# A change to a kernel

A Trainium2 kernel in Tile. Each change is traced through the code before it is run; then its result is given, and at the end why.

## The inputs

From the reference program:

~~~python
D_MODEL = 1024
BATCH = 1
SEQ = 256
DEPTH = 2
NORM_EPS = 1e-6
N_MOD = 6
Q_BLOCK = 128
NEG_INF = -1e30
SSD_HEADS = 16
SSD_HEAD_DIM = 64
SSD_INNER = SSD_HEADS * SSD_HEAD_DIM
SSD_STATE = 128
SSD_GROUPS = 2
SSD_CONV = 4
SSD_CONV_CH = SSD_INNER + 2 * SSD_GROUPS * SSD_STATE
SSD_CHUNK = 128
MLA_HEADS = 8
MLA_Q_RANK = 384
MLA_KV_RANK = 256
MLA_NOPE = 64
MLA_ROPE = 32
MLA_V = 64
ROPE_THETA = 10000.0
GLA_HEADS = 4
GLA_DK = 128
GLA_DV = 256
GLA_GATE_RANK = 16
GLA_GATE_NORM = 16.0
GLA_CHUNK = 64
NSA_HEADS = 8
NSA_GROUPS = 2
NSA_HEAD_DIM = 64
NSA_CMP_BLOCK = 32
NSA_CMP_STRIDE = 16
NSA_CMP_HIDDEN = 256
NSA_SEL_BLOCK = 64
NSA_N_SEL = 16
NSA_WINDOW = 512
NSA_FORCE = 1e4
FFN_HIDDEN = -(-8 * D_MODEL // (3 * 256)) * 256
L0_SIZES = (SSD_INNER, SSD_CONV_CH, SSD_HEADS, MLA_Q_RANK, MLA_KV_RANK, MLA_ROPE)
L0_IN = sum(L0_SIZES)
L0_CAT = SSD_INNER + MLA_HEADS * MLA_V
L1_IN = sum(L1_SIZES)
L1_CAT = GLA_HEADS * GLA_DV + NSA_HEADS * NSA_HEAD_DIM
DEPTH_2 = 1
def setup_inputs(seed=0):
    out = dict(first_inputs(seed))
    for name, value in second_inputs(seed + 1).items():
        if name != "x":
            out[name + "_2"] = value
    return out
def setup_inputs(seed=0):
    import zlib
    import numpy as np
    out = dict(_drawn_inputs(seed))
    spreads = {}
    factors = {'l0_conv_b': 5.803,
     'l0_d_skip': 2.888,
     'l0_q_a_norm_g': 8.0,
     'l0_kv_a_norm_g': 3.098,
     'l1_ada_b': 2.788,
     'l1_b_gk': 8.0,
     'l1_cmp_pos': 3.804,
     'norm_mix_g_2': 8.0,
     'gmlp_norm_g_2': 8.0,
     'norm_xa_g_2': 8.0,
     'norm_mem_g_2': 8.0,
     'norm_ffn_g_2': 47.104,
     'final_g_2': 32.277}
    for name, (base, spread) in spreads.items():
        noise = np.random.default_rng([zlib.crc32(name.encode()), seed]).standard_normal(out[name].shape)
        drawn = base * np.exp(spread * noise) if base else spread * noise
        out[name] = jnp.asarray(drawn.astype(out[name].dtype))
    for name, factor in factors.items():
        out[name] = (out[name] * factor).astype(out[name].dtype)
    return out
~~~

## The kernel

This version passes the check below. Parts that the changes do not touch are left out, as marked.

~~~python
import contextlib
import math
import numpy as np
import concourse.bass as bass
import concourse.tile as tile
from concourse import mybir
F32 = mybir.dt.float32
F32R = mybir.dt.float32r
B06 = mybir.dt.bfloat16
F16 = mybir.dt.float16
I32 = mybir.dt.int32
U32 = mybir.dt.uint32
# ... lines 13 to 157 left out
def tile_kernel(tc, A, out, tap=None, stop=None):
    nc = tc.nc
    V, S, G, PE = nc.vector, nc.scalar, nc.gpsimd, nc.tensor
# ... lines 161 to 163 left out
    with contextlib.ExitStack() as ctx:
# ... lines 165 to 264 left out
        def tail(acc, parts, post, between=None):
            turns = []
            for tb in range(2):
# ... lines 268 to 270 left out
                turns.append(post(acc[tb], tb))
# ... lines 272 to 276 left out
        def lin_k(src, pool, chunks, post, turn, pre, keep=3, begun=None):
# ... lines 278 to 280 left out
            for k, get in enumerate(chunks):
# ... lines 282 to 292 left out
                else:
                    parts.append((a, w))
# ... lines 295 to 307 left out
        V.tensor_scalar(ident, it, 0.0, None, op0=ALU.is_equal)
# ... lines 309 to 316 left out
        def rms_steps(groups, n, out, eng=None):
            ng = len(groups)
            ps = ps_at([128, 2, ng], name="ss")
# ... lines 320 to 340 left out
            for g in range(ng):
# ... lines 342 to 346 left out
                out.append(o)
        def rsqrt(r, ss, scale):
            v, y, a = r[:, 0], r[:, 1], r[:, 2]
            V.tensor_scalar(v, ss, scale, EPS, op0=ALU.mult, op1=ALU.add)
# ... lines 351 to 387 left out
        def rows(cols):
            gr = early.tile([128, 2, 512], F32, name="gr", tag="gr", bufs=1)
            for half in range(2):
                p = ps_at([128, 4, 128], name="gr")
                for c in range(4):
                    d = pools.hp.tile([128, 128], F32, name="dg", tag="dg", bufs=3)
                    V.tensor_scalar(d, ident, cols[:, 4 * half + c:4 * half + c + 1], None, op0=ALU.mult)
                    PE.matmul(p[:, c], ones, d, start=True, stop=True)
                S.activation(gr[:, half], p.rearrange("p a b -> p (a b)"), AF.Copy)
            return gr
# ... lines 398 to 474 left out
        der = [cst.tile([128, 32], F32, name=f"der{l}") for l in range(2)]
        def ada(l, parts, js=range(8), wpool=None, bufs=2, raw_=False):
            for part in parts:
# ... lines 478 to 492 left out
                if d:
                    V.scalar_tensor_tensor(der[l][:, 8 * d[0]:8 * d[0] + 8], mod[l][:, s], d[2], vec(d[1]),
                                           op0=ALU.add, op1=ALU.mult)
        def pipe(jobs, lag=1):
            wait = []
            for front, back in jobs:
                r = front()
                wait.append((back, r))
# ... lines 501 to 514 left out
        def attend(ap, heads, full=False, first=True, last=True, gate=None, held=None, wait=False):
            w, m = 512 if full else 384, len(heads)
            rng = [(0, 256), (256, 512)] if full else [(0, 128), (128, 384)]
            def front():
                ss = [ps_at([128, w], name="sc") for _ in heads]
                nm = ap.tile([128, 4, m], F32, name="nm", tag="nm", bufs=4)
                for qb, (a, e) in enumerate(rng):
                    for s, (q, k, _, _, bias) in zip(ss, heads):
                        PE.matmul(s[:, a:e], q[:, qb * 128:qb * 128 + 128], k if full or qb else k[:, :128],
                                  start=qb == 0, stop=full, skip_group_check=True)
                if not full:
                    for s, (_, _, _, _, bias) in zip(ss, heads):
# ... lines 527 to 529 left out
                for i, s in enumerate(ss):
                    for qb, (a, e) in enumerate(rng):
                        V.tensor_reduce(nm[:, qb, i:i + 1], s[:, a:e], AX.X, ALU.max, negate=True)
                for i, s in enumerate(ss):
# ... lines 534 to 537 left out
                if gate is not None:
                    V.tensor_tensor(nm[:, 0:2], nm[:, 0:2], gate, op=ALU.mult)
# ... lines 540 to 543 left out
            def back(Ps):
                mats = []
                for P, (_, _, v, o, _) in zip(Ps, heads):
# ... lines 547 to 557 left out
                    mats.append([one, two])
# ... lines 559 to 575 left out
        def layer0():
            with contextlib.ExitStack() as ctx0:
# ... lines 578 to 615 left out
                def scale(k):
# ... lines 617 to 619 left out
                    V.scalar_tensor_tensor(der[0][:, k:k + 1], mod[0][:, j], 1.0, vec("mix_pre0", k),
# ... lines 621 to 634 left out
                for k in range(8):
                    b = mod[0][:, k:k + 1]
                    S.activation(xn[:, k], xn[:, k], AF.Copy, scale=der[0][:, k:k + 1])
# ... lines 638 to 647 left out
                zs = P0.tile([128, 8, T], F32, name="zs")
# ... lines 649 to 777 left out
                def keys(c):
                    if not wk:
                        wk.append(wload(A["wkvb"][0]))
# ... lines 781 to 786 left out
                def vlin():
                    lin_a(A["wkvb"], 1, kn, 2, 2, 512, lambda tb, ps: S.activation(v[:, tb], ps, AF.Copy))
                qs, ks = (4, 5, 6, 6), (4, 5, 6, 7)
                for c in range(8):
                    lin_b(A["w0"], 5 + c, 1, h, 8, 8, 1, lambda _, ps: conv(c, ps))
                    for j in range(2):
                        if c in ((0, 1, 2), (1, 2, 3))[j]:
                            next(steps[j], None)
                    if c > 0:
                        to_xd(c - 1)
                    for u in [i for i in range(4) if qs[i] == c]:
                        lin_b(A["wqb"], u, 1, qn, 3, 3, 2, lambda e, ps: evq(2 * u + e, ps), bank=ps_lo)
                    for u in [i for i in range(4) if ks[i] == c]:
                        keys(u)
                    if c == 7:
                        vlin()
                    fill(1, Q0)
                to_xd(7)
                for u in [i for i in range(4) if ks[i] == 8]:
                    keys(u)
                Q.close()
                W0 = ctx0.enter_context(tpool(name="l0w", bufs=2))
                y = xbc
                py = {}
                def ssm_norm(g):
                    out = []
                    yield from rms_steps([[y[:, 4 * g + i:4 * g + i + 2] for i in (0, 2)]], 512, out, V if g else None)
                    for k in range(4 * g, 4 * g + 4):
                        V.scalar_tensor_tensor(y[:, k], y[:, k], vec("ssm_g", k), out[0], op0=ALU.mult, op1=ALU.mult)
                ssm = [ssm_norm(g) for g in range(2)]
                hs, hm = [], []
                def silu(g):
                    S.activation(zs[:, 4 * g:4 * g + 4], zs[:, 4 * g:4 * g + 4], AF.Silu)
                def ssd_head(hh):
                    c, e, g = hh // 2, hh % 2, hh // 8
                    if e == 0:
                        py[c] = lazy(lambda: ps_lo([128, T], name="py"))
                    def front():
                        p = ps_at([128, 384], name="seg")
                        L = W0.tile([128, 2, 128], F32, name="Lm", tag="Lm", bufs=4)
                        for tb in range(2):
                            S.activation(L[:, tb], strict, AF.Copy, scale=dtt[:, 1, tb, hh:hh + 1])
                        PE.matmul(p[:, 0:256], L[:, 0], UO, start=True, stop=False)
                        PE.matmul(p[:, 128:256], dtt[:, 1, 1, hh:hh + 1].to_broadcast([128, 128]), UO[:, :128],
                                  start=False, stop=True)
                        PE.matmul(p[:, 256:384], L[:, 1], UO[:, :128], start=True, stop=True)
                        E = W0.tile([128, 384], F32, name="E", tag="E", bufs=5)
                        S.activation(E, p, AF.Exp)
                        mark = V.tensor_tensor(E, E, ST[:, g], op=ALU.mult)
                        with tc.issue_after(mark.ins):
                            fill(2 if hh % 2 else 1, W0)
                            if e == 0:
                                lin_b(A["w0"], 18 + c, 1, h, 8, 8, 1, lambda _, ps: S.activation(zs[:, c], ps, AF.Copy))
                        if hh == 9:
                            silu(0)
                        return E
                    def back(E):
                        o = lambda: py[c]()[e * 64:e * 64 + 64]
                        side_by_side(hs, [
                            lambda: PE.matmul(o(), xd[:, 0, hh * 64:hh * 64 + 64], E[:, :256], start=True, stop=False,
                                              skip_group_check=True),
                            lambda: PE.matmul(o()[:, 128:], xd[:, 1, hh * 64:hh * 64 + 64], E[:, 256:], start=False,
                                              stop=True, skip_group_check=True)], e == 0)
                        if e:
                            V.scalar_tensor_tensor(y[:, c], xbc[:, c], vec("dskip", c), py[c](),
                                                   op0=ALU.mult, op1=ALU.add)
                            if c == 4:
                                V.tensor_tensor(y[:, 0:4], y[:, 0:4], zs[:, 0:4], op=ALU.mult)
                        if hh in (10, 11, 12):
                            next(ssm[0], None)
                    return front, back
                po = {}
                def mla_head(hh):
                    c, e = hh // 2, hh % 2
                    if e == 0:
                        po[c] = lazy(lambda: ps_lo([128, T], name="po"))
                    job = attend(W0, [(q[:, hh], kT[:, hh], [v[:, b, hh * 64:hh * 64 + 64] for b in range(2)],
                                       lambda: po[c]()[e * 64:e * 64 + 64], cb)], held=hm, wait=e == 0)
                    if e:
                        job = after(job, lambda: S.activation(om[:, c], po[c](), AF.Copy))
# ... lines 867 to 882 stand in the diff
                gr = grs[0]
                n = raw(early, der[0][:, 16:24], mod[0][:, 24:32])
                pt = P0.tile([128, 2, 2, 512], F32, name="pt", tag="xd", bufs=1)
                lin_k(lambda k: A["wo0"][ks_[k]], W0, [lambda i=i: part(i) for i in range(12)],
                      lambda y, tb: postnorm(y, gr, tb, n, pt), None,
                      lambda: ahead(A["wf0"][0, 0], A["wf0"][0, 1]))
                n.norms()
            nx_.append(n)
            tap("x1", x)
        mvd = ctx.enter_context(tpool(name="mvd", bufs=1, space=bass.MemoryType.DRAM)).tile(
            [128, 2, 512], F32, name="mvd")
        def ffn(l):
            with tpool(name=f"ffn{l}", bufs=2) as F:
                n = nx_.pop()
                h = n.h
                acc = accs()
                def unit(j):
                    def front():
                        bank = ps_at if j == 1 else ps_mm
                        pg, pu = bank([128, T + 2]), bank([128, T + 2])
                        for u, ps in enumerate((pg, pu)):
                            w = wload(A[f"wf{l}"][j, u])
                            mm3s(ps, [(sl(w, k), sl(h, k)) for k in range(8)], True, True)
                        g = F.tile([128, T], F32, name="g", tag="g", bufs=3)
                        up = F.tile([128, T], F32, name="up", tag="up", bufs=2)
                        bg = F.tile([128, 1], F32, name="bg", tag="bg", bufs=3)
                        V.tensor_tensor(g, pg[:, :T], n.r, op=ALU.mult)
                        V.tensor_copy(bg, pg[:, T:T + 1])
                        S.activation(g, g, AF.Silu, bias=bg)
                        V.tensor_tensor(up, pu[:, :T], n.r, op=ALU.mult)
                        V.scalar_tensor_tensor(g, up, pu[:, T:T + 1], g, op0=ALU.add, op1=ALU.mult)
                        a = pair(F, [128, T], "a", bufs=4)
                        mark = split(a, g)
                        with tc.issue_after(mark):
                            if l == 1 and j < 8:
                                ada(1, (5,), (j,), F)
                            if l == 0:
                                for i in range(min(36, 36 * j // 21), min(36, 36 * (j + 1) // 21)):
                                    ada(*((0, (5,)) if i < 8 else (1, (i // 8 - 1,))), (i % 8,), F)
                        return a
                    return front
                keep = 3
                parts = []
                m = raw(F, vec("norm_mem"), ps=lambda tb: ps_at)
                for j in range(22):
                    a = unit(j)()
                    if j in (7, 9):
                        tb = (7, 9).index(j)
                        mt = F.tile([128, 1, 1024], F32, name="mt", tag="mt", bufs=2)
                        nc.sync.dma_start(mt, A["mem"][:, tb:tb + 1])
                        m.turn(tb, halves(mt, 0))
                        norm(halves(mt, 0), m.tok[:, tb:tb + 1])
                    if j == 12:
                        m.spread()
                    if j == 14:
                        gr = rows(der[l][:, 24:32])
                    if j > 0:
                        parts[-1] += (wload(A[f"wd{l}"][j - 1]),)
                        if j <= 22 - keep:
                            both(acc, *parts.pop(), j == 1, False)
                    parts.append((a,))
                parts[-1] += (wload(A[f"wd{l}"][21]),)
                ahead(*[A["xv"][i] if l == 0 else A["xk"][i] for i in range(2)])
                pt = F.tile([128, 2, 2, 512], F32, name="pt", tag="pt", bufs=1)
                n = raw(early, *((der[1][:, 0:8], mod[1][:, 0:8]) if l == 0 else (vec("norm_mix"),)))
                if l == 1:
                    kv_["pool"] = opened("kvm", side="right")
                if l == 0:
                    mt = F.tile([128, 2, 512], F32, name="mvt", tag="mvt", bufs=1)
                    pss = lazy(lambda: [ps_mm([128, 512]) for _ in range(2)])
                else:
                    mt = kv_["k"] = kv_["pool"].pool.tile([128, 4, T], F32, name="mk_")
                def memory(i):
                    if l == 1:
                        return lin_b(A["xk"], i, 1, m.h, 8, 8, 1,
                                     lambda _, ps: V.tensor_tensor(mt[:, i], ps, m.r, op=ALU.mult))
                    w = wload(A["xv"][i])
                    for tb in range(2):
                        for k in range(2):
                            mm3(pss()[tb], sl(m.h, 2 * i + k, slice(tb * 128, tb * 128 + 128)), sl(w, k),
# ... lines 963 to 967 left out
                units = iter(range(4))
# ... lines 969 to 977 left out
            nx_.append(n)
            tap(f"x{2 + 2 * l}", x)
        def layer1():
            with contextlib.ExitStack() as ctx1:
# ... lines 982 to 1196 left out
                def heads(i, br, po):
                    R = [slice(64 * g, 64 * g + 64) for g in range(2)]
                    job = attend(W1, [(nq[R[g], i], ks[R[g], br],
                                       [vsw[:, b, 128 * br + 64 * g:128 * br + 64 * g + 64] for b in range(2)],
                                       lambda g=g: po()[R[g]], ab[:, 4 * g + i]) for g in range(2)],
                                 gate=gb[:, 1 + br, i::4].rearrange("p g q -> p q g"), first=br == 0, last=False)
# ... lines 1203 to 1210 left out
                def gla(hh):
                    if hh % 2 == 0:
                        yg["ss"] = W1.tile([128, 4, 4], F32, name="gss", tag="gss", bufs=2)
# ... lines 1214 to 1220 left out
                    for tb in range(2):
                        sq = pools.hp.tile([128, 512], F32, name="sq", tag="sq", bufs=pools.nq[0])
                        e = 2 * (hh % 2) + tb
                        S.activation(sq[:, :256], p[:, tb], AF.Square, accum_out=yg["ss"][:, 3, e:e + 1])
                def gla_norm(hh):
                    ss = yg["ss"]
                    rsqrt(ss, ss[:, 3], 1.0 / 256)
                    for i in range(2):
                        p = yg[hh + i]
                        t = yg[hh + i] = W1.tile([128, 2, 256], F32, name="yg", tag="yg", bufs=2)
                        for tb in range(2):
                            S.activation(t[:, tb], p[:, tb], AF.Copy, scale=ss[:, 1, 2 * i + tb:2 * i + tb + 1])
# ... lines 1233 to 1239 left out
                moves = iter(range(36, 48))
                def unit(c):
                    if c >= 4:
                        i = next(moves, None)
# ... lines 1244 to 1249 left out
                units = iter(range(16))
                merge(0, gq, gk)
                jobs = []
                for i in range(8):
                    jobs.append(level(i))
                    if i % 2 == 0:
                        po = lazy(lambda: ps_lo([128, T], name="pno"))
                    jobs.append(heads(i // 2, i % 2, po))
                    for _ in range((0, 1, 1, 1, 1, 1, 1, 1)[i]):
                        jobs.append((lambda: unit(next(units)), lambda _: None))
                pipe(jobs, 2)
                tap("AT", AT)
                for f in '01a.w.x.23.c.y.z...':
                    if f == ".":
                        unit(next(units))
# ... lines 1265 to 1275 left out
                gr = rows(der[1][:, 8:16])
                n = raw(early, der[1][:, 16:24], mod[1][:, 24:32])
# ... lines 1278 to 1283 left out
            nx_.append(n)
            tap("x3", x)
        def mix2():
            with contextlib.ExitStack() as ctx2:
# ... lines 1288 to 1328 left out
                rest = iter(range(12, 16))
# ... lines 1330 to 1333 left out
                jobs = []
                for c in range(4):
# ... lines 1336 to 1339 left out
                    jobs.append(after(job, lambda po=po, c=c: split(sl(oa, c), po())))
                    jobs.append((lambda: extra(1), lambda _: None))
                pipe(jobs, 1)
# ... lines 1343 to 1393 left out
            nx_.append(n)
# ... lines 1395 to 1425 left out
        def cross():
            with tpool(name="xa", bufs=1) as P3, tpool(name="xaw", bufs=2) as W3:
# ... lines 1428 to 1444 left out
                jobs = []
                for f in '0a1b2c3dwx':
                    jobs.append(query(int(f)) if f in "0123" else head("abcd".index(f)) if f in "abcd" else
                                (lambda i="wxyz".index(f): xo.go(*((0, 0), (0, 2))[i]), lambda _: None))
                pipe(jobs, 2)
# ... lines 1450 to 1454 left out
        def peer():
            with contextlib.ExitStack() as ctx4:
# ... lines 1457 to 1469 left out
                for tb in range(2):
                    ds.append(N4.pool.tile([128, 128], F32, name="dg", tag="dg", bufs=2))
# ... lines 1472 to 1505 left out
                def route(hh):
# ... lines 1507 to 1522 left out
                    for tb in range(2):
# ... lines 1524 to 1530 left out
                        picks.append((cand, tv, tp))
# ... lines 1532 to 1560 left out
                for hh in range(8):
                    now = route(hh)
                    for i in range(8):
                        next(now)
                        if late and i in (0, 1, 3, 4):
                            next(late, None)
# ... lines 1567 to 1624 left out
                def begin(j):
# ... lines 1626 to 1631 left out
                    parts.append((a, wload(A["pu"][j])))
                    for half in range(2):
                        mm_t(acc, *parts[j], 0, half, j == 0, False)
                jobs = [group(t0) for t0 in range(0, T, 4)]
                for j, at in reversed(list(enumerate((64, 64, 64)))):
                    jobs.insert(at, (lambda j=j: begin(j), lambda _: None))
                pipe(jobs)
# ... lines 1639 to 1700 left out
~~~

## The check

Each version is built for the chip and then run in the instruction-level simulator with its race detector on. The run must end, and the outputs must be finite and agree with the reference within bounds. A version can fail by a data race, a semaphore race, a deadlock, NaN or inf, wrong values, a read of memory that it has not written, or a refusal by the build. The simulator fills memory that was never written with NaN and refuses most reads of bytes that still belong to an earlier tile. Tile gives a tile its slot at its first write; tiles of one tag take their slots in the order in which the code first writes them, while other ready work may be reordered; a deadlock over slots is found when the kernel is built.

## Change 1, to the kernel above

~~~diff
--- before.py
+++ after.py
@@ -867,16 +867,19 @@
                     return job
                 grs = []
                 jobs = []
-                for hh in range(8):
-                    if hh == 3:
-                        jobs.append((lambda: grs.append(rows(der[0][:, 8:16])), lambda _: None))
-                    jobs += [ssd_head(2 * hh), mla_head(hh), ssd_head(2 * hh + 1)]
+                ss, ms = iter(range(16)), iter(range(8))
+                def gate():
+                    silu(1)
+                    V.tensor_tensor(y[:, 4:8], y[:, 4:8], zs[:, 4:8], op=ALU.mult)
+                for f in "smssmssmsrsmssmsssssssgmmnnm":
+                    jobs.append({"s": lambda: ssd_head(next(ss)), "m": lambda: mla_head(next(ms)),
+                                 "r": lambda: (lambda: grs.append(rows(der[0][:, 8:16])), lambda _: None),
+                                 "g": lambda: (lambda: None, lambda _: gate()),
+                                 "n": lambda: (lambda: None, lambda _: next(ssm[1], None))}[f]())
                 pipe(jobs, 4)
-                silu(1)
-                V.tensor_tensor(y[:, 4:8], y[:, 4:8], zs[:, 4:8], op=ALU.mult)
                 ks_ = [0, 1, 2, 3, 8, 9, 10, 11, 4, 5, 6, 7]
                 def part(i):
-                    if i in (1, 4, 7):
+                    if i == 1:
                         next(ssm[1], None)
                     k = ks_[i]
                     return om[:, k - 8] if k >= 8 else y[:, k]
~~~

### Trace

1. The diff, hunk by hunk.
- First part: the fixed loop `ssd, mla, ssd` with `rows` before `hh == 3` is replaced by the string "smssmssmsrsmssmsssssssgmmnnm". This touches the order of `ssd_head`, `mla_head` and `rows` jobs, the `ps_lo` tiles `py` and `po`, the held lists `hs` and `hm`, and the tags `E` (5 slots) and `Lm` (4 slots).
- `silu(1)` and `y[:, 4:8] *= zs[:, 4:8]` move from after `pipe(jobs, 4)` into a back-only job "g". Two `next(ssm[1], None)` calls become back-only jobs "n".
- Second part: `part(i)` advances `ssm[1]` at `i == 1` only, where it used to do so at 1, 4 and 7.

2. Job list by index: 0 s0, 1 m0, 2 s1, 3 s2, 4 m1, 5 s3, 6 s4, 7 m2, 8 s5, 9 rows, 10 s6, 11 m3, 12 s7, 13 s8, 14 m4, 15 s9, 16 s10, 17 s11, 18 s12, 19 s13, 20 s14, 21 s15, 22 g, 23 m5, 24 m6, 25 n, 26 n, 27 m7. That is 16 s and 8 m, so neither `next(ss)` nor `next(ms)` runs dry. The dictionary holds lambdas and only `[f]()` is called, so one iterator advances per letter.

3. `pipe` appends `(back, r)` after each front. The lines that pop it, 501 to 514, are left out. Read as a lag of 4, back i is traced after front i+4, and backs keep job order. `lambda _: gate()` accepts the `None` that its front returns. The passing `rows` job already has a back that takes its argument and ignores it.

4. Does `gate` read unwritten or unfinished data? `zs[:, c]` is written in the front of `ssd_head(2c)`, by `lin_b(A["w0"], 18 + c, ...)`. `zs[:, 7]` comes from s14 at front 20. `y[:, c]` is written in the back of the odd head, and `y[:, 7]` at back 21. The gate is back 22, after both. `silu(1)` is traced exactly once. Group 0 still holds together: `silu(0)` sits in front 15 (hh 9), after `zs[:, 3]` at front 10. The multiply under `c == 4` is at back 15, and the three `ssm[0]` steps are at backs 16, 17 and 18. That order is unchanged.

5. Number of `ssm[1]` steps. It was three before (i = 1, 4, 7) and is three now (backs 25, 26 and `part(1)`), matching the three that `ssm[0]` gets. The first step follows the gate at back 22, so the sum of squares sees gated `y`. `ks_` puts chunks 4 to 7 at i = 8 to 11, after `part(1)`. If `lin_k` calls getters in order, as `for k, get in enumerate(chunks)` shows, the scaling `y[:, k] * ssm_g * out[0]` is traced before the first read of `y[:, 4]`.

6. PSUM tile of `rms_steps`. `ps = ps_at([128, 2, ng], name="ss")` is taken at back 25, and the last step is at `part(1)`. Every front has been traced by then: front 27 precedes back 24 under lag 4. In between lies only back 27, the back of `attend`, whose allocations (lines 547 to 575) are left out. For comparison, `ssm[0]` steps now fall at backs 16 to 18, traced beside fronts 20 to 22. Fronts 20 and 21 each take a `ps_at` "seg" tile, which `S.activation(E, p, AF.Exp)` reads inside the same front. Such a tile is freed once that read is done, and the slot count of `ps_at` is not printed.

7. Tag `E`, 5 slots, under seven SSD heads in a row (jobs 15 to 21). Front i writes a new `E` while jobs i-4 to i-1 still hold theirs. At front 19 the tiles of s9, s10, s11, s12 and s13 are live: five, equal to `bufs=5`. Back 15 is then traced and frees s9's before front 20 writes. The count meets the constant exactly. `Lm` is read by the matmuls of its own front, so four slots suffice.

8. Attention tiles in flight. The old order had an `m` every third job, so at most two fronts were outstanding under lag 4. The new tail is m5 at 23, m6 at 24 and m7 at 27. At front 27 back 23 has not yet been traced, so three heads hold `P`. `nm` has `bufs=4`, which covers three. The slot count of the `P` tile is in lines 527 to 529, which are left out. If it were two, front 27 would wait on the readers of m5, which are traced later. The value of 4 for `nm` is the only printed count. Score tiles "sc" are taken and reduced in the front.

9. `ps_lo` lifetimes. `py[c]` and `po[c]` are lazy and are written by matmuls handed to `side_by_side`, which gets `e == 0` as its last argument; its body is left out. If the even head's matmuls are held until the odd head's back, each tile is written and read in one back and nothing lingers. If they are not held, `po[2]` lives from back 14 (m4) to back 23 (m5), across `py[4]` to `py[7]`. In the old order `po[c]` spanned only three backs. With one tag this is a slot concern, but `wait=e == 0` with `held=hm` points to deferral. Under deferral m4's held matmuls stay untraced from back 14 until back 23.

10. Step 9 bears on the count in step 8. At front 27 the heads m4, m5, m6 and m7 may all be unfinished: four, where the old order with holding had m0, m1 and m2 at front 7 (back 4 after front 8), so three. `nm` has exactly four slots, and it is consumed in the front. What the held matmuls keep are the `mats` made in m4's back at 14, and its `P` is freed there if transposed in the back. The next `mats` come only at back 23, so two heads' worth are live, as before. `P` in flight is then m5, m6 and m7: three against two before.

11. Pairing in `hs` and `hm`. The SSD heads stay in order 0 to 15 and the MLA heads 0 to 7, so each odd head follows its even one in its own list. `om[:, c]` is copied after each odd head, with `om[:, 3]` at back 27, before `part(7)`. `rows` at job 9 fills `grs[0]` before `gr = grs[0]`. The accumulation flags within each head are untouched. Tile orders the `zs` and `y` accesses across ScalarE and VectorE. The `Silu` between `Exp` activations costs table loads only.

12. Weighing. Data order closes on the printed lines: gate after back 21, three norm steps, and scaling before chunk 4 is read. No operand or tile is new. The remaining exposure is a slot deadlock at build, from three attention heads in flight or from `ps_at` and `ps_lo` slots, and it rests on unprinted counts. The riskiest new access is `y[:, 4:8] *= zs[:, 4:8]` inside the pipe, closed by its place as back 22 after `y[:, 7]` is written at back 21. The forecast is a pass.

Verdict before the run: it passes the check (chance of passing: 66 in 100).

### Result

The version passed the check. It also gave the right result on a Trainium2 chip.

## Why change 1 passed

A near version read memory that it had not written, or went out of bounds:

~~~text
RuntimeError: Attempt to read data for sbuf tensor zs_304 (id: 55) accessed memory that's potentially conflicting with
  - wn_233 (line 603, 
~~~

From that version to this one:

~~~diff
--- before.py
+++ after.py
@@ -872,5 +872,5 @@
                     silu(1)
                     V.tensor_tensor(y[:, 4:8], y[:, 4:8], zs[:, 4:8], op=ALU.mult)
-                for f in "smsrsmssmssmsssmssssgmmnnm":
+                for f in "smssmssmsrsmssmsssssssgmmnnm":
                     jobs.append({"s": lambda: ssd_head(next(ss)), "m": lambda: mla_head(next(ms)),
                                  "r": lambda: (lambda: grs.append(rows(der[0][:, 8:16])), lambda _: None),
~~~

The job string decides which heads exist: `ssd_head(next(ss))` runs once per "s", and nothing checks that `ss` is used up. The rule comes from the code. In the printed lines `zs[:, c]` is first written only under `if e == 0` in the front of head 2c, while `silu(1)` reads all of `zs[:, 4:8]`. The gate also multiplies `y[:, 4:8]`, and `y[:, 7]` is finished in the back of head 15. All sixteen heads must therefore be traced before "g".

The passing string holds 16 "s", at jobs 0, 2, 3, 5, 6, 8, 10, 12, 13 and 15 to 21, with "g" at job 22. Head 14 writes `zs[:, 7]` and head 15 finishes `y[:, 7]` before the gate. The old loop over `range(8)` gave this count by construction.

The near string has 26 letters against 28, with 8 "m" but only 14 "s". Heads 14 and 15 are never traced, so `zs[:, 7]` is never written. The message reports a read of `zs_304` in memory still tied to `wn_233`. It does not name the instruction; it is likely the `AF.Silu` activation of `silu(1)`, the first reader of that chunk. On a chip that version would gate chunk 7 with stale bytes and lack two heads' output (not run).

The trace in hindsight. Steps 2 and 4 decided it: 16 "s" counted, and `zs[:, 7]` written at front 20 before the gate at back 22.

Step 6, "In between lies only back 27", is false: back 26, `raw(early, ...)` and the start of `lin_k` with `part(0)` also lie there. Step 9, "spanned only three backs", fails for `po[1]`: m2 was job 7 and m3 job 11, four apart. The same gap breaks step 8's "an `m` every third job", though its count of two fronts stands. Step 7's count of five `E` tiles holds only if `side_by_side` holds nothing back: under the deferral that step 9 reads, s10's `E` is unread until back 17, after front 21, which makes six against `bufs=5`; the build found no deadlock there.

Step 3 guessed how `pipe` applies the printed lag of 4, since the lines that pop a back are left out, and steps 6 to 10 inherit that guess. Steps 9 and 10 also guessed at `side_by_side`. The build settles the slot doubts on `P`, `ps_at` and `ps_lo`: no deadlock was found.

To carry over. Where a counted loop is replaced by a schedule string that draws from iterators, count each letter against the iterator's range, since too few letters silently drop the last heads. Then check that a job reading a whole slice, such as `zs[:, 4:8]`, comes after the writer of its last chunk.
